# A change to a kernel

A Trainium2 kernel in raw Bass. Each change is traced through the code before it is run; then its result is given, and at the end why.

## The inputs

From the reference program:

~~~python
D_MODEL = 1024
BATCH = 1
SEQ = 512
DEPTH = 2
N_MIXERS = 2
N_A_LAYERS = (DEPTH + 1) // 2
N_B_LAYERS = DEPTH // 2
HEAD_DIM = 64
ATTN_SCALE = HEAD_DIM ** -0.5
A_DILATED = ((128, 1), (512, 4), (2048, 16))
A_N_GROUPS = 3
A_HEADS_PER_GROUP = D_MODEL // HEAD_DIM
A_HEADS = A_N_GROUPS * A_HEADS_PER_GROUP
A_GROUP_WIDTH = A_HEADS_PER_GROUP * HEAD_DIM
A_IN_COLS = A_N_GROUPS * 3 * A_GROUP_WIDTH
B_HEADS = D_MODEL // HEAD_DIM
B_WIDTH = B_HEADS * HEAD_DIM
B_IN_COLS = 3 * B_WIDTH + B_HEADS
Q_BLOCK = 128
REL_BUCKETS = 32
REL_MAX_DIST = 2048
N_GROUPS = 4
EXPERTS_PER_GROUP = 4
N_EXPERTS = N_GROUPS * EXPERTS_PER_GROUP
EXPERT_FF = D_MODEL // 4
TOP_K_IN_GROUP = 2
EPS = 1e-6
NEG_INF = -1e30
DEPTH_2 = 1
SSM_WIDTH = D_MODEL // 2
SSM_GROUP_SIZE = 16
SSM_GROUPS = SSM_WIDTH // SSM_GROUP_SIZE
SSM_STATE = 64
DT_MIN = 1e-3
DT_MAX = 1e-1
POOL_WIDTH = D_MODEL // 2
POOL_WINDOWS = (2, 4, 8, 16)
POOL_GROUPS = len(POOL_WINDOWS)
_drawn_inputs = setup_inputs
def setup_inputs(seed=0):
    out = dict(first_inputs(seed))
    for name, value in second_inputs(seed + 1).items():
        if name != "x":
            out[name + "_2"] = value
    return out
def setup_inputs(seed=0):
    import zlib
    import numpy as np
    out = dict(_drawn_inputs(seed))
    spreads = {}
    factors = {'norm_mix': 8.0,
     'norm_ffn': 4.099,
     'rel_bias': 4.679,
     'a_q_norm': 8.0,
     'a_k_norm': 8.0,
     'b_f_bias': 8.0,
     'b_q_norm': 8.0,
     'b_k_norm': 8.0,
     'router_group_b': 8.0,
     'router_expert_b': 8.0,
     'b_in_2': 40.01,
     'ssm_log_dt_2': 46.904,
     'ssm_lam_re_2': 64.0,
     'ssm_lam_im_2': 44.152,
     'ssm_b_re_2': 62.744,
     'ssm_b_im_2': 64.0,
     'ssm_c_re_2': 62.552,
     'ssm_c_im_2': 63.672,
     'ssm_b_glu_2': 64.0,
     'norm_g_2': 8.0,
     'ssm_d_2': 2.771,
     'ssm_w_glu_2': 7.877,
     'pool_scale_2': 8.0}
    for name, (base, spread) in spreads.items():
        noise = np.random.default_rng([zlib.crc32(name.encode()), seed]).standard_normal(out[name].shape)
        drawn = base * np.exp(spread * noise) if base else spread * noise
        out[name] = __import__('jax').numpy.asarray(drawn.astype(out[name].dtype))
    for name, factor in factors.items():
        out[name] = (out[name] * factor).astype(out[name].dtype)
    return out
~~~

## The kernel

This version passes the check below. Parts that the changes do not touch are left out, as marked.

~~~python
from contextlib import ExitStack
import numpy as np
import concourse.bass as bass
from concourse import mybir
F32 = mybir.dt.float32
F32R = mybir.dt.float32r
ALU = mybir.AluOpType
ACT = mybir.ActivationFunctionType
AX = mybir.AxisListType.X
P = 128
SEQ = 512
D = 1024
# ... lines 13 to 31 left out
SG = 32
SC = 16
SP_ = 64
ST = SG * SP_ // P
CH = 8
NCH = SEQ // CH
ADA_AFTER = ((1, 1, 0), (2, 1, 1), (2, 1, 1))
POOL_WINDOWS = (2, 4, 8, 16)
# ... lines 40 to 78 left out
class Lane:
    def __init__(self, sem):
        self.sem, self.count, self.steps, self.reached = sem, 0, [], {}
    def wait(self, marks):
        for mark in marks:
            if mark is None:
                continue
            sem, value = mark
            if self.reached.get(sem.name, 0) < value:
                self.reached[sem.name] = value
                self.steps.append((None, (sem, value), {}, None))
    def do(self, instruction, *args, after=(), signal=True, **kw):
# ... lines 91 to 95 left out
        self.steps.append((instruction, args, kw, (self.sem, 1)))
        return (self.sem, self.count)
    def last(self):
        return (self.sem, self.count) if self.count else None
# ... lines 100 to 117 left out
def build(nc, a, out):
    ctx = ExitStack()
    with ctx:
        def sb(name, shape, dt=F32):
            return ctx.enter_context(nc.sbuf_tensor(name, shape, dt))
        def sem(name):
            return ctx.enter_context(nc.semaphore(name))
        bank = [ctx.enter_context(nc.psum_tensor(f"bank{i}", [P, 512], F32)) for i in range(8)]
        pe, act, dve, pool = (Lane(sem(f"{n}_done")) for n in ("pe", "act", "dve", "pool"))
        sp = Lane(sem("sp_unused"))
        V, S, T, G = nc.vector, nc.scalar, nc.tensor, nc.gpsimd
        dma_count = {}
        def dma(lane, engine, dst, src, s, after=()):
            lane.wait(after)
            dma_count[s.name] = dma_count.get(s.name, 0) + 16
            lane.steps.append((engine.dma_start, (dst, src), {}, (s, 16)))
            return (s, dma_count[s.name])
# ... lines 135 to 140 left out
        mul, add, sub = ALU.mult, ALU.add, ALU.subtract
# ... lines 142 to 147 left out
        slot_sem = [sem(f"slot{i}_loaded") for i in range(SLOTS)]
# ... lines 149 to 162 left out
        edge = sb("edge", [P, 4, 16])
# ... lines 164 to 185 left out
        s_cols, s_const, s_x, s_bias, s_scratch, s_out = (sem(n) for n in (
            "columns_loaded", "constants_loaded", "x_loaded", "bias_rows", "scratch_moved", "out_stored"))
        cols_in = dma(sp, nc.sync, cols[:, :], a["cols"], s_cols)
        for dst, src in ((ident, "ident"), (halves, "halves"), (ones, "ones")):
            const_in = dma(pool, G, dst[:, :], a[src], s_const)
        x_in = dma(act, S, x[:, :, :], a["x"], s_x)
# ... lines 192 to 197 left out
        def load_next():
# ... lines 199 to 201 left out
            loaded.append((i, tile, dma(sp, nc.sync, tile, a[name][unit], slot_sem[i], users)))
# ... lines 203 to 266 left out
        def halve(value, high, low, after, dst_free=(), engine=None):
# ... lines 268 to 281 left out
        def ada_unit(layer, unit, banks, products=ada_prod, multiplier=(pool, G)):
# ... lines 283 to 440 left out
        def attention(layer, g, f, side, proj):
# ... lines 442 to 460 left out
            def bias_of(hh, i, k0, w):
# ... lines 462 to 468 left out
                m = pool.do(G.tensor_scalar, tile[:, 0:w], table[:, 2 * f + hh, 0:w],
                            cq[:, i, 2 * f + hh:2 * f + hh + 1], None, add,
                            after=[*users, head_rows[2 * f + hh], cq_ready[0]])
                m = pool.do(G.affine_select, out=tile[:, w - P:w], in_=tile[:, w - P:w],
# ... lines 473 to 707 left out
        for dst, src in ((onehot, "onehot"), (masked, "masked"), (rel, "rel_bias")):
            bias_in = dma(pool, G, dst, a[src], s_bias)
        for tile in bias2.tiles:
            cleared = pool.do(G.memset, tile[:, :, 384:512], NEG)
        diag_dram = a["diag_scratch"]
        flat = diag_dram.tensor
        def load_bias(f):
# ... lines 715 to 717 left out
            dma(act, S, tile[:, :, 0:256], diagonals(DIAG_AT[0], P, 256), s_table, [stored, cleared, *after])
            m = dma(act, S, tile[:, :, 256:384], diagonals(DIAG_AT[1], P, P), s_table)
            for q in range(4):
                m = dma(act, S, tile[32 * q:32 * q + 32, :, 480 - 32 * q:512 - 32 * q],
                        diagonals(DIAG_AT[2], 32, 32), s_table)
            pair_bias[f] = (ti, tile, m)
        s_table = sem("bias_tile_loaded")
        sums = Norm()
        for n in range(16):
            ada_unit(0, n, proj_banks, first_prod, (pool, G) if n % 3 == 0 else (dve, V))
# ... lines 728 to 736 left out
        stored = dma(pool, G, diag_dram, diag, s_bias, [diag_done])
# ... lines 738 to 750 left out
        def moe(layer, sums, beside=lambda turn_, banks: None):
# ... lines 752 to 765 left out
            s_router = sem(f"router{layer}_loaded")
            for dst, src in ((router_w, a[f"w_router{layer}"]), (router_b, a[f"b_router{layer}"]),
                             (first, a["first"])):
                router_in = dma(pool, G, dst, src, s_router, attended)
# ... lines 770 to 834 left out
            def products(e, n):
                gi, gb, gu = banks.take()
                g_done = linear(f"w_gate{layer}", 2 * e + n, lambda k: h_in[k], gb[:, :], gu)
                si, st, su = silu.take()
                s_ = act.do(S.activation, st, gb[:, :], ACT.Silu, after=[g_done, *su])
                banks.used(gi, s_)
# ... lines 841 to 845 left out
            def gated(e, parts):
# ... lines 847 to 852 left out
                for n, (si, st, m) in enumerate(parts):
# ... lines 854 to 856 left out
                    m = halve(st, high, low, [m], hid_free[side], (pool, G))
# ... lines 858 to 892 left out
        s_f = sem("forget_loaded")
# ... lines 894 to 897 left out
        f_in = dma(pool, G, f_w, a["w_f"], s_f, moe_done)
# ... lines 899 to 958 left out
        bb_re, bb_im, cre_t, cim_t, bre_t, bim_t = placed(4720, *[(ST, SC)] * 6)
        ba_re, ba_im = placed(6720, *[(ST, CH, SC)] * 2)
        ca_re, ca_im = placed(10816, *[(ST, 9, SC)] * 2)
        t16a, t16b = placed(1088, *[(ST, SC)] * 2)
        taps = cut(0, [SG, P])[0:16, :]
        s_ssm, s_taps = sem("ssm_loaded"), sem("taps_moved")
        tap_dram = a["tap_scratch"]
        lre, lim = col("lam_re", 0, ST), col("lam_im", 0, ST)
        def c(fn, *args, after=(), **kw):
            return dve.do(fn, *args, after=[dve.last(), *after], **kw)
# ... lines 969 to 975 left out
        def over_c(v):
            return v.unsqueeze(2).broadcast_to([P, ST, SC])
        ssm = {}
        def load_parameters():
            for dst, src in ((bre_t, "b_re"), (bim_t, "b_im"), (cre_t, "c_re"), (cim_t, "c_im")):
                ssm["in"] = dma(pool, G, dst, a[src], s_ssm, attended)
# ... lines 982 to 1021 left out
                c(V.tensor_tensor, par[name], par["t1"], par["den"], mul)
            c(V.memset, pw_re[:, 0, :], 1.0)
            c(V.memset, pw_im[:, 0, :], 0.0)
        def power(n):
            cmul(pw_re[:, n, :], pw_im[:, n, :], pw_re[:, n - 1, :], pw_im[:, n - 1, :],
                 par["are"], par["aim"], par["t1"], par["t2"])
        def input_weights():
            dve.wait([ssm["in"]])
            cmul(bb_re, bb_im, over_c(par["cre"]), over_c(par["cim"]), bre_t, bim_t, t16a, t16b)
        squared = [(par["cos"], par["sin"])]
        def square(n):
            dst = (par["are"], par["aim"]) if n % 2 == 0 else (par["cre"], par["cim"])
            cmul(*dst, *squared[-1], *squared[-1], par["t1"], par["t2"])
            squared.append(dst)
            c(V.tensor_tensor, par["mag8"], *([par["mag8" if n else "mag"]] * 2), mul)
        def output_weights(n):
            pr, pi = over_c(pw_re[:, n, :]), over_c(pw_im[:, n, :])
            c(V.tensor_tensor, t16a, pr, cre_t, mul)
            c(V.tensor_tensor, t16b, pi, cim_t, mul)
            c(V.tensor_tensor, ca_re[:, :, n, :], t16a, t16b, sub)
            c(V.tensor_tensor, t16a, pr, cim_t, mul)
            c(V.tensor_tensor, t16b, pi, cre_t, mul)
            c(V.tensor_tensor, t16a, t16a, t16b, add)
            ssm["ca"] = c(V.tensor_scalar, ca_im[:, :, n, :], t16a, -1.0, None, mul)
        def delayed_inputs(n):
            ssm["ba"] = cmul(ba_re[:, :, CH - 1 - n, :], ba_im[:, :, CH - 1 - n, :],
                             over_c(pw_re[:, n, :]), over_c(pw_im[:, n, :]), bb_re, bb_im, t16a, t16b)
        def tap_rows(q, banks):
            for par_ in range(2):
                i, b, users = banks.take()
                steps = []
                for j in range(2):
                    g = 4 * q + 2 * j + par_
                    s_, rows = g // 2, slice(SP_ * (g % 2), SP_ * (g % 2) + SP_)
                    o = b[0:SC, P * j:P * j + P]
                    for n, (bb, ca) in enumerate(((bb_re, ca_re), (bb_im, ca_im))):
                        steps.append((o, bb[rows, s_, :], ca[rows, s_, 0:CH, :].rearrange("p n c -> p (n c)"),
                                      n == 0, n == 1))
                done = matmuls(steps, [ssm["ca"], *users])
                taps_in = act.do(S.activation, taps[:, 4 * q + par_:4 * q + par_ + 3:2, :],
                                 b[0:SC, 0:256].rearrange("p (j n) -> p j n", j=2), ACT.Copy,
                                 after=[done, ssm["ba"], ssm["experts"]])
                banks.used(i, taps_in)
            if q == SG // 4 - 1:
                ssm["taps"] = dma(pool, G, tap_dram, taps, s_taps, [taps_in])
        first_steps = [load_parameters, sine, cosine, transition, input_factor,
                       *[lambda n=n: power(n) for n in range(1, CH + 1)], input_weights,
                       *[lambda n=n: square(n) for n in range(3)]]
        last_steps = [step for n in range(CH + 1) for step in
                      ((lambda n=n: output_weights(n)), (lambda n=n: delayed_inputs(n)))][:-1]
        def ssm_beside(turn_, banks):
            if turn_ < 25:
                if turn_ >= 4 and first_steps:
                    first_steps.pop(0)()
                return
            if turn_ < 32:
                assert not first_steps
                for step in last_steps[:3]:
                    step()
                del last_steps[:3]
                return
            assert not last_steps
            if turn_ == 32:
                ssm["experts"] = pool.last()
            tap_rows(turn_ - 32, banks)
        sums = moe(1, sums, ssm_beside)
        ua, za = placed(0, *[(4, SEQ)] * 2)
        ub = cut(4432, [4, SEQ])
        rot_re, rot_im, tw1, tw2 = placed(4432, *[(ST, NCH)] * 4)
        win_a, win_b = placed(6480, (SEQ,), (SEQ,))
        u_chunks = cut(8528, [SG, NCH])
        ya = cut(8528, [4, SEQ])
        ga, gb = placed(10816, (8, SEQ), (8, SEQ))
        toep = cut(15424, [SG, P])
        bt = toep.rearrange("p (r s) n -> p r s n", r=2)
        bt_re, bt_im = bt[:, 0], bt[:, 1]
        pool_w = cut(19008, [4, P])
        w_re, w_im, s_re, s_im = placed(19520, *[(ST, NCH)] * 4)
        y_sb = cut(19520, [SG, NCH])
        ta, tc_ = placed(19520, *[(4, SEQ)] * 2)
        tb_ = cut(4432, [4, SEQ])
        ya_high, ya_low = (nc.alloc_sbuf_tensor_at(f"ya_{name}", [P, 4, SEQ], F32R, offset=arena_at + 4 * at)
                           for name, at in (("high", 0), ("low", 6480)))
        s_u, s_y, s_pool = sem("u_moved"), sem("y_moved"), sem("pool_loaded")
        h_in = sums.apply(lambda k: col("norm_g", k), None, [])
        banks2 = Rotation([bank[i] for i in (0, 1, 3, 4)])
        banks2.users = [list(moe_done) for _ in banks2.users]
        taps_stored = ssm["taps"]
        def project_in(n, dst, func, permuted=False, after=()):
            i, b, users = banks2.take()
            done = linear("w_in2", n, lambda k: h_in[k], b[:, :], users)
            src = b[:, :]
            if permuted:
                src = src.rearrange("p (c i) -> p i c", i=CH)
                dst = dst.rearrange("p (i c) -> p i c", i=CH)
            m = act.do(S.activation, dst, src, func, bias=col("b_in", n), after=[done, *after])
            banks2.used(i, m)
            return m
        r = Rotation([bank[i] for i in (5, 6, 7)])
        r.users = [list(moe_done) for _ in r.users]
        ua_in = []
        for n in range(4):
            ua_in.append(project_in(n, ua[:, n, :], ACT.Identity, True, [taps_stored]))
            src, dst = ((ba_re, bt_re), (ba_im, bt_im))[n // 2]
            for q in (8 * (n % 2), 8 * (n % 2) + 4):
                i, b, users = r.take()
                turned = transposes([(b[:, P * j:P * j + P],
                                      src[:, q + j, :, :].rearrange("p n c -> p (n c)"))
                                     for j in range(4)], [ssm["ba"], *users])
                m = act.do(S.activation, dst[:, q:q + 4, :].rearrange("p s n -> p (s n)"), b[:, :],
                           ACT.Copy, after=[turned])
# ... lines 1133 to 1143 stand in the diff
        n, step_ = 1, squared[-1]
        alt = [(par["cre"], par["cim"]), (par["nre"], par["den"])]
        za_in = []
        while n < NCH:
            bc = [v.unsqueeze(2).broadcast_to([P, ST, n]) for v in step_]
            cmul(rot_re[:, :, n:2 * n], rot_im[:, :, n:2 * n], rot_re[:, :, 0:n], rot_im[:, :, 0:n],
                 bc[0], bc[1], tw1[:, :, 0:n], tw2[:, :, 0:n])
            nxt = alt[0] if step_[0] is not alt[0][0] else alt[1]
            cmul(nxt[0], nxt[1], step_[0], step_[1], step_[0], step_[1], par["t1"], par["t2"])
            step_ = nxt
            n *= 2
            if len(za_in) < 4:
                t = len(za_in)
                za_in.append(project_in(4 + t, za[:, t, :], ACT.Identity, True, [taps_stored]))
        r = Rotation([bank[i] for i in (5, 6, 7, 2)])
        r.users = [[bt_in, *norm_free] for _ in r.users]
        for dst, turned_b in ((w_re, bt_re), (w_im, bt_im)):
            for q in range(4):
                bi, b, users = r.take()
                steps = [(b[:, P * s_:P * s_ + P], turned_b[:, 4 * q + s_, :],
                          u_chunks[:, 8 * q + 2 * s_:8 * q + 2 * s_ + 2, :], True, True) for s_ in range(4)]
                done = matmuls(steps, [u_in, bt_in, *users])
                for e in range(2):
                    rows_ = slice(SP_ * e, SP_ * e + SP_)
                    w_done = act.do(S.activation, dst[rows_, 4 * q:4 * q + 4, :],
                                    b[rows_, :].rearrange("p (s e n) -> p s e n", s=4, e=2)[:, :, e, :],
                                    ACT.Copy, after=[done])
                r.used(bi, w_done)
        norm_free[:] = [w_done]
        toep_clear = pool.do(G.memset, toep, 0.0, after=[done])
# ... lines 1174 to 1180 stand in the diff
            zb.append(tile[:, :])
            zb_users.append((rotation, i, users))
        def gate_in(t):
            zb_in.append(project_in(12 + t, zb[t], ACT.Identity, after=zb_users[t][2]))
        c(V.tensor_tensor, tw1, w_re, rot_re, mul, after=[w_done])
        c(V.tensor_tensor, tw2, w_im, rot_im, mul)
        c(V.tensor_tensor, s_re, tw1, tw2, add)
        c(V.tensor_tensor, tw1, w_im, rot_re, mul)
        c(V.tensor_tensor, tw2, w_re, rot_im, mul)
        turned_back = c(V.tensor_tensor, s_im, tw1, tw2, sub)
        gate_in(0)
        for s_ in range(ST):
            for dst, src in ((w_re, s_re), (w_im, s_im)):
                scanned = dve.do(V.tensor_tensor_scan, dst[:, s_, :],
                                 par["mag8"][:, s_:s_ + 1].broadcast_to([P, NCH]), src[:, s_, :], 0.0,
                                 mul, add, after=[turned_back])
            if s_ == ST // 2:
                gate_in(1)
        gate_in(2)
        c(V.memset, s_re[:, :, 0], 0.0)
        c(V.memset, s_im[:, :, 0], 0.0)
        L = NCH - 1
        s_done = cmul(s_re[:, :, 1:], s_im[:, :, 1:], w_re[:, :, 0:L], w_im[:, :, 0:L],
                      rot_re[:, :, 0:L], rot_im[:, :, 0:L], tw1[:, :, 0:L], tw2[:, :, 0:L])
        gate_in(3)
        for half in range(2):
            for e in range(2):
                bi, b, users = r.take()
                steps = []
                for s_ in range(8):
                    sx = 8 * half + s_
                    g = 2 * sx + e
                    rows = slice(SP_ * e, SP_ * e + SP_)
                    o = b[:, NCH * s_:NCH * s_ + NCH]
                    steps.append((o, toep[:, g, :], u_chunks[:, g, :], True, False))
                    steps.append((o, ca_re[rows, sx, 1:, :].rearrange("p n c -> p (n c)"),
                                  s_re[rows, sx, :], False, False))
                    steps.append((o, ca_im[rows, sx, 1:, :].rearrange("p n c -> p (n c)"),
                                  s_im[rows, sx, :], False, True))
                done = matmuls(steps, [s_done, toep_in, u_in, *users])
                y_out = act.do(S.activation, y_sb[:, 16 * half + e:16 * half + 16:2, :],
                               b[:, :].rearrange("p (s n) -> p s n", s=8), ACT.Copy, after=[done])
# ... lines 1223 to 1233 stand in the diff
        def window_means(gi):
            win, cur, span, flip = POOL_WINDOWS[gi], ub[:, gi, :], 1, 0
            while span < win:
                dst = (win_a, win_b)[flip]
                c(V.tensor_tensor, dst[:, span:], cur[:, span:], cur[:, 0:SEQ - span], add,
# ... lines 1239 to 1245 stand in the diff
            ga_in = project_in(16 + n, ga[:, n, :], ACT.Sigmoid)
            pooled.append(window_means(n))
        def gelu(t):
            c(V.scalar_tensor_tensor, ya[:, t, :], ua[:, t, :], col("ssm_d", t), ya[:, t, :], mul, add,
              after=[y_in])
            c(V.tensor_tensor, ta[:, t, :], ya[:, t, :], ya[:, t, :], mul)
            c(V.tensor_tensor, ta[:, t, :], ta[:, t, :], ya[:, t, :], mul)
            m = c(V.scalar_tensor_tensor, ta[:, t, :], ta[:, t, :], 0.044715, ya[:, t, :], mul, add)
            return act.do(S.activation, ta[:, t, :], ta[:, t, :], ACT.Tanh,
                          scale=float(np.sqrt(2 / np.pi)), after=[m])
        def gelu_end(t, m):
            c(V.tensor_scalar, ta[:, t, :], ta[:, t, :], 1.0, 0.5, add, mul, after=[m])
            m = c(V.tensor_tensor, ya[:, t, :], ta[:, t, :], ya[:, t, :], mul)
            return (ya_high[:, t, :], ya_low[:, t, :],
# ... lines 1260 to 1271 stand in the diff
            unit = Unit("w_glu", u)
            for j in range(2):
                i, b, users = banks2.take()
                done = unit.times(b[:, :], lambda k: ya_in[k], users, range(4 * j, 4 * j + 4),
                                  final=j == 1)
                m = act.do(S.activation, ta[:, 2 * u + j, :], b[:, :], ACT.Sigmoid,
                           bias=col("b_glu", 2 * u + j), after=[done])
                banks2.used(i, m)
                glu.append(m)
        glu_read = done
        def mixed_pool(gi):
            i, b, users = banks2.take()
            done = matmuls([(b[:, :], pool_w[:, gi, :], tc_[:, gi, :], True, True)],
                           [pooled[gi], pool_in, *users])
            m = act.do(S.activation, tc_[:, gi, :], b[:, :], ACT.Copy, scale=col("pool_scale", gi),
                       after=[done])
            banks2.used(i, m)
            m2 = act.do(S.activation, tb_[:, gi, :], zb[gi], ACT.Sigmoid, after=[pooled[-1], zb_in[gi]])
            c(V.tensor_tensor, tb_[:, gi, :], tb_[:, gi, :], zb[gi], mul, after=[m, m2])
            m = c(V.tensor_tensor, tc_[:, gi, :], tc_[:, gi, :], tb_[:, gi, :], mul)
            rotation, i, _ = zb_users[gi]
            rotation.used(i, m)
            return m
        def gated_y(t):
            m = act.do(S.activation, tb_[:, t, :], za[:, t, :], ACT.Sigmoid, after=[yb_ready[t]])
            c(V.tensor_tensor, tb_[:, t, :], tb_[:, t, :], za[:, t, :], mul, after=[m])
            c(V.tensor_tensor, tb_[:, t, :], tb_[:, t, :], ta[:, t, :], mul, after=glu)
            return c(V.tensor_tensor, ua[:, t, :].rearrange("p (n i) -> p i n", i=CH),
                     ya[:, t, :].rearrange("p (i n) -> p i n", i=CH),
# ... lines 1301 to 1311 stand in the diff
                 for t in range(4)]
        yb_in = [(h_high[:, 4 + t, :], h_low[:, 4 + t, :],
                  halve(tc_[:, t, :], h_high[:, 4 + t, :], h_low[:, 4 + t, :], [yb_ready[t], projected]))
                 for t in range(4)]
        merged = []
        for u in range(4):
            done_u = {}
            for name, src, gate in (("w_branch_a", ya_in, ga), ("w_branch_b", yb_in, gb)):
                unit = Unit(name, u)
                for j in range(2):
                    n = 2 * u + j
                    i, b, users = banks2.take()
                    done = unit.times(b[:, :], lambda k: src[k], users, range(4 * j, 4 * j + 4),
                                      final=j == 1)
                    m = dve.do(V.tensor_tensor, gate[:, n, :], gate[:, n, :], b[:, :], mul,
                               after=[done, gb_in])
                    banks2.used(i, m)
                    done_u[name, j] = m
            for j in range(2):
                n = 2 * u + j
                m = pool.do(G.tensor_tensor, ga[:, n, :], ga[:, n, :], gb[:, n, :], add,
                            after=[done_u["w_branch_a", j], done_u["w_branch_b", j]])
                m = halve(ga[:, n, :], merged_high[:, n, :], merged_low[:, n, :], [m])
                merged.append((merged_high[:, n, :], merged_low[:, n, :], m))
        banks3 = Rotation(but2)
        banks3.users = [[done_u["w_branch_b", 1], glu[-1], y_out] for _ in banks3.users]
        sums = project_out("w_out2", None, lambda k: merged[k], banks3)
        inverse = sums.scale()
        for k in range(KT):
            m = dve.do(V.scalar_tensor_tensor, x[:, k, :], x[:, k, :], col("final_g", k), rs[:, :],
                       mul, mul, after=[inverse])
            stored = dma(act, S, out[:, k, :], x[:, k, :], s_out, [m])
        act.wait([stored, x_in])
        block = ctx.enter_context(nc.Block())
        @block.sync
        def _(engine):
            sp.play(engine)
        @block.tensor
        def _(engine):
            pe.play(engine)
        @block.scalar
        def _(engine):
            act.play(engine)
        @block.vector
        def _(engine):
            dve.play(engine)
        @block.gpsimd
        def _(engine):
            pool.play(engine)
def bucket_rows():
    onehot = np.zeros((32, 704), np.float32)
    masked = np.zeros((16, 704), np.float32)
    for g, r in enumerate(DILATION):
        for j in range(DIAG[g]):
            dist = j - (31 if g == 2 else 127)
            if 0 <= dist <= P:
                d = dist * r
                if d < 16:
                    b = d
                else:
                    b = 16 + int(np.float32(np.log(np.float32(d) / np.float32(16)))
                                 / np.float32(np.log(2048 / 16)) * np.float32(16))
                onehot[min(b, 31), DIAG_AT[g] + j] = 1
            else:
                masked[:, DIAG_AT[g] + j] = NEG
    return onehot, masked
def units(w, k=KT):
    n = w.shape[1] // P
    return np.ascontiguousarray(w.reshape(k, P, n, P).transpose(2, 1, 0, 3)).reshape(n, P, k * P)
def half_units(w):
    n = w.shape[1] // (2 * P)
    return np.ascontiguousarray(w.reshape(4, P, n, 2, P).transpose(2, 1, 3, 0, 4)).reshape(n, P, UNIT)
def columns(v):
    return np.ascontiguousarray(v.reshape(-1, P).T)
def kernel(**inputs):
    import concourse.bacc as bacc
    from concourse.bass_utils import run_bass_kernel_spmd
    i = {k: np.asarray(v) for k, v in inputs.items()}
    arr = {}
    arr["x"] = np.ascontiguousarray(i["x"][0].T.reshape(KT, P, SEQ).transpose(1, 0, 2))
# ... lines 1392 to 1413 left out
    edge = np.ones((P, 4, 16), np.float32)
    for n, win in enumerate(POOL_WINDOWS):
        for t in range(16):
            edge[:, n, t] = win / min(t + 1, win)
    arr["edge"] = edge
# ... lines 1419 to 1440 left out
    for name in ("b_re", "b_im"):
        v = i[f"ssm_{name}_2"][0].reshape(ST, P, SC)
        arr[name] = np.ascontiguousarray(v.transpose(1, 0, 2))
    for name in ("c_re", "c_im"):
        v = i[f"ssm_{name}_2"][0].transpose(0, 2, 1).reshape(ST, P, SC)
# ... lines 1446 to 1451 left out
    for name, shape in (("diag_scratch", [16, 704]), ("tap_scratch", [SC, SG, P]),
                        ("u_scratch", [P, 4, CH, NCH]), ("y_scratch", [P, SG, NCH])):
# ... lines 1454 to 1459 left out
~~~

## The check

Each version is built for the chip and then run in the instruction-level simulator with its race detector on. The run must end, and the outputs must be finite and agree with the reference within bounds. A version can fail by a data race, a semaphore race, a deadlock, NaN or inf, wrong values, a read of memory that it has not written, or a refusal by the build. The simulator fills memory that was never written with NaN and refuses most reads of bytes that still belong to an earlier tile.

## Change 1, to the kernel above

~~~diff
--- before.py
+++ after.py
@@ -1133,11 +1133,11 @@
                 r.used(i, m)
         bt_in = m
         u_dram = a["u_scratch"]
-        stored = dma(pool, G, u_dram, ua.rearrange("p t (i c) -> p t i c", i=CH), s_u, ua_in)
+        stored = dma(act, S, u_dram, ua.rearrange("p t (i c) -> p t i c", i=CH), s_u, ua_in)
         view = u_dram.rearrange("(e c) t i n -> i c t e n", c=SC)
         for i in range(CH):
             for t in range(4):
-                u_in = dma(pool, G, u_chunks[SC * i:SC * i + SC, 8 * t:8 * t + 8, :], view[i][:, t], s_u,
+                u_in = dma(sp, nc.sync, u_chunks[SC * i:SC * i + SC, 8 * t:8 * t + 8, :], view[i][:, t], s_u,
                            [stored, turned])
         c(V.memset, rot_re[:, :, 0], 1.0, after=[turned])
         c(V.memset, rot_im[:, :, 0], 0.0)
@@ -1174,7 +1174,7 @@
         for i in range(CH):
             toep_in = dma(pool, G, toep[SC * i:SC * i + SC, :, SC * i:P],
                           tap_dram[:, :, 0:P - SC * i], s_taps, [taps_stored, toep_clear])
-        pool_in = dma(pool, G, edge[:, :, :], a["edge"], s_pool)
+        edge_in = dma(pool, G, edge[:, :, :], a["edge"], s_pool)
         zb, zb_users, zb_in = [], [], []
         for rotation in (sq, sq, vals, vals):
             i, tile, users = rotation.take()
@@ -1223,11 +1223,11 @@
                 r.used(bi, y_out)
         norm_free[:] = [y_out]
         y_dram = a["y_scratch"]
-        stored = dma(pool, G, y_dram, y_sb, s_y, [y_out])
+        stored = dma(act, S, y_dram, y_sb, s_y, [y_out])
         yv = y_dram.rearrange("(i c) (t e) n -> t e c i n", c=SC, e=8)
         for t in range(4):
             for e in range(8):
-                y_in = dma(pool, G, ya[SC * e:SC * e + SC, t, :].rearrange("p (i n) -> p i n", i=CH),
+                y_in = dma(sp, nc.sync, ya[SC * e:SC * e + SC, t, :].rearrange("p (i n) -> p i n", i=CH),
                            yv[t, e], s_y, [stored])
         pool_in = dma(pool, G, pool_w, a["pool_w"], s_pool, [done])
         ub_in = [project_in(8 + n, ub[:, n, :], ACT.Identity, after=[s_done]) for n in range(4)]
@@ -1239,7 +1239,7 @@
                   after=[ub_in[gi], y_out])
                 c(V.tensor_copy, dst[:, 0:span], cur[:, 0:span])
                 cur, span, flip = dst, 2 * span, 1 - flip
-            c(V.tensor_tensor, cur[:, 0:16], cur[:, 0:16], edge[:, gi, :], mul, after=[pool_in])
+            c(V.tensor_tensor, cur[:, 0:16], cur[:, 0:16], edge[:, gi, :], mul, after=[edge_in])
             return c(V.scalar_tensor_tensor, tc_[:, gi, :], cur, 1.0 / win, ub[:, gi, :], mul, sub)
         pooled = []
         for n in range(4):
@@ -1260,12 +1260,12 @@
                     halve(ya[:, t, :], ya_high[:, t, :], ya_low[:, t, :], [m, pooled[-1]]))
         ya_in, tanh_done = [], None
         for n in range(4):
-            ga_in = project_in(20 + n, ga[:, 4 + n, :], ACT.Sigmoid)
             if n:
                 ya_in.append(gelu_end(n - 1, tanh_done))
+            ga_in = project_in(20 + n, ga[:, 4 + n, :], ACT.Sigmoid)
             tanh_done = gelu(n)
+        ya_in.append(gelu_end(3, tanh_done))
         gb_in = project_in(24, gb[:, 0, :], ACT.Sigmoid)
-        ya_in.append(gelu_end(3, tanh_done))
         gb_in = project_in(25, gb[:, 1, :], ACT.Sigmoid)
         glu = []
         for u in range(2):
@@ -1301,11 +1301,11 @@
                      tb_[:, t, :].rearrange("p (i n) -> p i n", i=CH), mul, after=[glu_read])
         yb_ready, ya_ready = [], []
         for n in range(2, 8):
-            gb_in = project_in(24 + n, gb[:, n, :], ACT.Sigmoid)
             if n < 6:
                 yb_ready.append(mixed_pool(n - 2))
             if n > 3:
                 ya_ready.append(gated_y(n - 4))
+            gb_in = project_in(24 + n, gb[:, n, :], ACT.Sigmoid)
         projected = pe.last()
         ya_in = [(h_high[:, t, :], h_low[:, t, :],
                   halve(ua[:, t, :], h_high[:, t, :], h_low[:, t, :], [ya_ready[t], projected]))
~~~

### Trace

1. Hunks in order.
   - 1133: the `u_scratch` store moves pool to ACT, and the 32 `u_chunks` loads move pool to SP; semaphore `s_u`.
   - 1174: the `edge` load's mark is renamed `edge_in`; semaphore `s_pool`.
   - 1223: the `y_scratch` store moves to ACT, and the 32 `ya` loads move to SP; `s_y`.
   - 1239: the DVE multiply by `edge` waits `edge_in` instead of `pool_in`.
   - 1260: `gelu_end` is traced before the projection of its turn, and `gelu_end(3)` before projection 24.
   - 1301: projection 24+n is traced after `mixed_pool` and `gated_y`.

2. `s_u` values. The store adds 16, giving `stored = (s_u, 16)`. Loads i=0,t=0 and i=0,t=1 bring the totals 32 and 48; a middle one, i=4,t=0 (the 17th), brings 288; i=7,t=3 brings 16+32*16 = 528. Can SP's wait for 16 be met by a load? No load is issued before that wait, and all 32 sit behind it on SP. The matmuls wait `u_in` = 528, the full total.

3. Did pool order protect `u_chunks` or DRAM? The loads carry `[stored, turned]`. `stored` follows `ua_in`, whose four projections use `h_in` made from the sums of the finished moe. `turned` covers the last transposes out of `ba_re`/`ba_im`. Later, `toep_clear` waits `done` of matmuls that waited `u_in`. The two moves carry their own orders.

4. Could SP block? The loads wait for a store needing projections 0 to 3. The calls of `linear` for these are traced before the loads, so the weight loads they consume stand earlier on SP; later prefetches stand behind. ACT's store waits on activations already traced on ACT. No cycle shows in the printed lines; the body of `linear` is left out.

5. `s_y` repeats this: 16 for the store, then 32 to 528. `ya` shares offset 8528 with `u_chunks`, each 2048 floats. The store waits `y_out`, the last ACT copy, whose matmuls end the reads of `u_chunks`; SP waits the store. `gelu` waits `y_in` at 528. Weight loads for projections 8 and on are behind or already prefetched, and y needs none of them. HWDGE permits plain fp32 copies from ACT and SP.

6. `s_pool` values. `edge_in` is (s_pool, 16). Then `pool_in = dma(pool, G, pool_w, ..., [done])` gives 32. Before the change, `window_means` ran after that assignment and therefore waited 32, the total of both. It now waits 16.

7. Can the second load add before that wait passes? `pool_w` waits only `done`, a PE mark of the y matmuls. Those wait `s_done, toep_in, u_in` and bank users. `toep_in` marks loads issued before `edge`, so it says nothing of the edge load. No line before the `pool_w` issue waits (s_pool, 16). The first DVE wait on it comes in `window_means(0)`, which pool does not wait for. Both transfers may be in flight on one semaphore.

8. Does the shared Pool queue close it? The Trainium skill's DMA page says that sixteen engines each add one as their share lands, that two in-flight DMAs on one semaphore can pass an early threshold with mixed increments, and that one queue does not order completions. For example, 10 shares of `edge` plus 6 of `pool_w` make 16 while `edge` is partly unwritten. The multiply reads `edge[:, gi, :]` after just that wait. So the wait can be met by different increments, with a possible data race behind it.

9. Matmuls in `mixed_pool` wait `pool_in` at 32, the full total, so `pool_w` itself is covered.

10. Hunk 1260. `ya_high` sits at offset 0 over `ua`. `gelu(t)` reads `ua[:, t]` before `gelu_end(t)` overwrites it, and that order stays: gelu(0), gelu_end(0), projection 21, gelu(1), and at the end gelu(3), gelu_end(3), projection 24. `ya_low` at 6480 follows `pooled[-1]`. Weight order 20 to 25 is unchanged.

11. Hunk 1301. n=2 runs mixed_pool(0) then projection 26; n=4 mixed_pool(2), gated_y(0), 28; n=7 gated_y(3), 31. `projected = pe.last()` still covers projection 31, and `gb_in` is still the last mark. Banks go through `take`/`used`, so the changed order keeps its waits.

12. The queue moves and reorderings carry their waits. The remaining fault is the lowered threshold on `s_pool`: 16, with a second DMA's increments not ordered behind the wait. The expected first report is the semaphore race; values or a data race would be a consequence of it.

Verdict before the run: it fails with a semaphore race (chance of passing: 12 in 100).

### Result

The version failed with a semaphore race.

~~~text
SemaphoreRace: DVE (I-19573) waits for semaphore $125 pool_loaded >= 16, which can be met by Pool (I-20742) (incremented it to 16) and also by Pool (I-20744) (incremented it to 32): on hardware the wait may pass after either.
~~~

## Trying a fix

Steps 7 and 8 found this. I-19573 is the DVE multiply's wait for `pool_loaded` >= 16; I-20742 is the `edge` load reaching 16, and I-20744 the `pool_w` load reaching 32, which its own wait on `done` does not order behind I-20742.

~~~diff
--- before.py
+++ after.py
@@ -1230,5 +1230,5 @@
                 y_in = dma(sp, nc.sync, ya[SC * e:SC * e + SC, t, :].rearrange("p (i n) -> p i n", i=CH),
                            yv[t, e], s_y, [stored])
-        pool_in = dma(pool, G, pool_w, a["pool_w"], s_pool, [done])
+        pool_in = dma(pool, G, pool_w, a["pool_w"], s_pool, [done, edge_in])
         ub_in = [project_in(8 + n, ub[:, n, :], ACT.Identity, after=[s_done]) for n in range(4)]
         def window_means(gi):
~~~

Pool now waits for `pool_loaded` at 16 before it issues the `pool_w` load, so that load's increments come after all those the DVE wait counts. The totals stay 16 and 32. The `edge` load has no wait of its own and stands earlier on Pool, so no cycle arises. What remains is a fault in the moved transfers or reordered projections that the first report hid; their printed waits look complete. Chance of passing: 87 in 100.

The patched version passed the check.

The run confirms that the wait on `edge_in` before the `pool_w` load removes the report, and no second fault appeared; the patched version was not run on a chip. The patch cures the fault and keeps all of the change. It gives up the overlap of the two loads, and Pool work behind `pool_w` also stands behind that wait. No hunk was tested alone.

## Why change 1 failed

The deciding rule: for a wait for at least a count, an increment that the wait did not count is safe when it is ordered after the wait, or after the increments that were counted. The `pool_w` load was ordered after neither. Before the change the multiply waited for 32, the total of both loads, so no uncounted increment existed. By the Trainium skill's DMA page, a chip could read unfinished `edge` bytes (not run).

The trace in hindsight. The verdict before the run was right. Steps 6 to 8 decided it, and they hold. So do the recounts: 16 + 32*16 = 528, the 17th load brings 288, and 10 + 6 shares make 16. Step 4 rested on the left-out body of `linear`. The patched version keeps the queue moves and the reordering and passes, which settles the doubts of steps 3, 4, 5, 10 and 11 for this check. The data race behind the wait, raised in step 8, was not reported; the patched version removes its cause, since the `pool_w` load is issued only after the full count of the `edge` load.

To carry over. When a wait is narrowed from the last mark of a shared DMA semaphore to an earlier one, check that the later DMA on it is issued only after the wait has passed, or only after the earlier transfer's full count has arrived; either order is enough. Otherwise make the later DMA wait for that count, give the earlier transfer its own semaphore, or keep the wait at the total of both.
